# Modulation rows: bias handling, paired weight loads, and the schedule of the layer-0 FFN gate

A Trainium2 kernel in Tile, reviewed for correctness before it was run.

## The reference

~~~python
import math
import jax, jax.numpy as jnp
from jax import lax
import numpy as np
D_MODEL = 1024
BATCH = 1
SEQ = 512
DEPTH = 2
GRID_W = 64
CTX_LEN = 256
EPS = 1e-6
D_MIX = D_MODEL
A_WIDTH = D_MIX // 4
A_HEADS = 4
A_HEAD_DIM = A_WIDTH // A_HEADS
CHUNK = 128
B_WIDTH = D_MIX // 2
SSM_GROUP = 16
SSM_GROUPS = B_WIDTH // SSM_GROUP
SSM_STATE = 64
C_WIDTH = D_MIX - A_WIDTH - B_WIDTH
POOL_WINDOWS = (2, 4, 8, 16)
POOL_GROUP = C_WIDTH // len(POOL_WINDOWS)
D_IN = 2 * A_WIDTH + B_WIDTH + C_WIDTH
D_FF = ((-(-8 * D_MODEL // 3) + 255) // 256) * 256
kernel_name = "hybrid_gmlp_s5_pool_dit_prefix"
def rms_norm(x, g):
    xf = x.astype(jnp.float32)
    y = xf * lax.rsqrt(jnp.mean(xf * xf, axis=-1, keepdims=True) + EPS)
    return (y * g.astype(jnp.float32)).astype(x.dtype)
def layer_norm(x):
    xf = x.astype(jnp.float32)
    mu = jnp.mean(xf, axis=-1, keepdims=True)
    var = jnp.mean(jnp.square(xf - mu), axis=-1, keepdims=True)
    return ((xf - mu) * lax.rsqrt(var + EPS)).astype(x.dtype)
def modulate(h, shift, scale):
    return h * (1 + scale) + shift
def sincos_2d(rows, cols, dim):
    quarter = dim // 4
    omega = 1.0 / (10000.0 ** (jnp.arange(quarter, dtype=jnp.float32) / quarter))
    r = jnp.arange(rows, dtype=jnp.float32)[:, None] * omega
    cc = jnp.arange(cols, dtype=jnp.float32)[:, None] * omega
    er = jnp.concatenate([jnp.sin(r), jnp.cos(r)], axis=-1)
    ec = jnp.concatenate([jnp.sin(cc), jnp.cos(cc)], axis=-1)
    pe = jnp.concatenate([jnp.broadcast_to(er[:, None, :], (rows, cols, dim // 2)),
                          jnp.broadcast_to(ec[None, :, :], (rows, cols, dim // 2))], axis=-1)
    return pe.reshape(rows * cols, dim)
def spatial_gating(z, w_s, b_s):
    bsz, n, _ = z.shape
    z = jax.nn.gelu(z)
    u, v = jnp.split(z, 2, axis=-1)
    v = layer_norm(v.reshape(bsz, n // CHUNK, CHUNK, A_HEADS, A_HEAD_DIM))
    s = jnp.einsum('hpq,bkqhd->bkphd', w_s, v) + b_s.T[None, None, :, :, None]
    return u * s.reshape(bsz, n, A_WIDTH)
def ssm_discretize(lam_re, lam_im, log_dt, b_re, b_im):
    lam = lax.complex(lam_re.astype(jnp.float32), lam_im.astype(jnp.float32))
    dt = jnp.exp(log_dt.astype(jnp.float32))[:, None]
    lam_bar = jnp.exp(lam * dt)
    b = lax.complex(b_re.astype(jnp.float32), b_im.astype(jnp.float32))
    b_bar = ((lam_bar - 1.0) / lam)[..., None] * b
    return lam_bar, b_bar
def diag_scan(lam_bar, bu, h0, reverse):
    if h0 is not None:
        edge = bu.shape[1] - 1 if reverse else 0
        bu = bu.at[:, edge].add(lam_bar * h0)
    a = jnp.broadcast_to(lam_bar, bu.shape)
    def combine(e1, e2):
        a1, b1 = e1
        a2, b2 = e2
        return a1 * a2, a2 * b1 + b2
    _, h = lax.associative_scan(combine, (a, bu), reverse=reverse, axis=1)
    return h
def ssm_mixer(u_lat, u_ctx, lam_re, lam_im, log_dt, b_re, b_im, c_re, c_im, d, glu_w, glu_b, need_ctx):
    def groups(u):
        return u.reshape(u.shape[0], u.shape[1], SSM_GROUPS, SSM_GROUP).astype(jnp.float32)
    g_lat, g_ctx = groups(u_lat), groups(u_ctx)
    df = d.astype(jnp.float32)
    y_lat = df * g_lat
    y_ctx = df * g_ctx if need_ctx else None
    for k, reverse in enumerate((False, True)):
        lam_bar, b_bar = ssm_discretize(lam_re[k], lam_im[k], log_dt[k], b_re[k], b_im[k])
        cm = lax.complex(c_re[k].astype(jnp.float32), c_im[k].astype(jnp.float32))
        bu_ctx = jnp.einsum('blgh,gph->blgp', g_ctx.astype(jnp.complex64), b_bar)
        h_ctx = diag_scan(lam_bar, bu_ctx, None, reverse)
        h_end = h_ctx[:, 0] if reverse else h_ctx[:, -1]
        bu_lat = jnp.einsum('blgh,gph->blgp', g_lat.astype(jnp.complex64), b_bar)
        h_lat = diag_scan(lam_bar, bu_lat, h_end, reverse)
        y_lat = y_lat + jnp.einsum('ghp,blgp->blgh', cm, h_lat).real
        if need_ctx:
            y_ctx = y_ctx + jnp.einsum('ghp,blgp->blgh', cm, h_ctx).real
    def glu(y, dtype):
        g = jax.nn.gelu(y.reshape(y.shape[0], y.shape[1], B_WIDTH)).astype(dtype)
        return g * jax.nn.sigmoid(g @ glu_w + glu_b)
    out_lat = glu(y_lat, u_lat.dtype)
    out_ctx = glu(y_ctx, u_ctx.dtype) if need_ctx else None
    return out_lat, out_ctx
def window_mean(x, w):
    n = x.shape[-2]
    cs = jnp.cumsum(x.astype(jnp.float32), axis=-2)
    cs = jnp.concatenate([jnp.zeros_like(cs[..., :1, :]), cs], axis=-2)
    t = np.arange(n)
    lo = np.clip(t - w // 2, 0, n)
    hi = np.clip(t - w // 2 + w, 0, n)
    cnt = (hi - lo).astype(np.float32)[:, None]
    return ((jnp.take(cs, hi, axis=-2) - jnp.take(cs, lo, axis=-2)) / cnt).astype(x.dtype)
def pool_mixer(p, pool_w, pool_scale, rows):
    bsz, n, _ = p.shape
    outs = []
    for i, w in enumerate(POOL_WINDOWS):
        pg = p[..., i * POOL_GROUP:(i + 1) * POOL_GROUP]
        if rows is None:
            m = window_mean(pg, w)
        else:
            m = window_mean(pg.reshape(bsz, rows, GRID_W, POOL_GROUP), w).reshape(bsz, n, POOL_GROUP)
        outs.append((m - pg) @ pool_w[i])
    return jnp.concatenate(outs, axis=-1) * pool_scale
def mixing_sublayer(h_lat, h_ctx, rows, need_ctx, w_in, w_out, sgu_w, sgu_b,
                    lam_re, lam_im, log_dt, b_re, b_im, c_re, c_im, d, glu_w, glu_b,
                    pool_w, pool_scale):
    b_lo, b_hi = 2 * A_WIDTH, 2 * A_WIDTH + B_WIDTH
    z_lat = h_lat @ w_in
    if need_ctx:
        z_ctx = h_ctx @ w_in
        u_ctx = z_ctx[..., b_lo:b_hi]
    else:
        u_ctx = h_ctx @ w_in[:, b_lo:b_hi]
    a_lat = spatial_gating(z_lat[..., :b_lo], sgu_w, sgu_b)
    s_lat, s_ctx = ssm_mixer(z_lat[..., b_lo:b_hi], u_ctx, lam_re, lam_im, log_dt, b_re, b_im,
                             c_re, c_im, d, glu_w, glu_b, need_ctx)
    p_lat = pool_mixer(z_lat[..., b_hi:], pool_w, pool_scale, rows)
    m_lat = jnp.concatenate([a_lat, s_lat, p_lat], axis=-1) @ w_out
    m_ctx = None
    if need_ctx:
        a_ctx = spatial_gating(z_ctx[..., :b_lo], sgu_w, sgu_b)
        p_ctx = pool_mixer(z_ctx[..., b_hi:], pool_w, pool_scale, None)
        m_ctx = jnp.concatenate([a_ctx, s_ctx, p_ctx], axis=-1) @ w_out
    return m_lat, m_ctx
def swiglu(h, w_gate, w_up, w_down):
    return (jax.nn.silu(h @ w_gate) * (h @ w_up)) @ w_down
def setup_inputs(seed: int = 0) -> dict:
    key = jax.random.key(seed)
    ks = jax.random.split(key, 32)
    f32 = jnp.float32
    def nrm(k, shape, scale):
        return jax.random.normal(k, shape, f32) * scale
    lam_im0 = math.pi * jnp.arange(SSM_STATE, dtype=f32)
    return {
        "x": nrm(ks[0], (BATCH, SEQ, D_MODEL), 1.0),
        "c": nrm(ks[1], (BATCH, D_MODEL), 1.0),
        "ctx": nrm(ks[2], (BATCH, CTX_LEN, D_MODEL), 1.0),
        "c_ctx": nrm(ks[3], (D_MODEL,), 1.0),
        "w_mod": nrm(ks[4], (DEPTH, D_MODEL, 6 * D_MODEL), 0.5 * D_MODEL ** -0.5),
        "b_mod": nrm(ks[5], (DEPTH, 6 * D_MODEL), 0.02),
        "norm_mix_pre": 1.0 + nrm(ks[6], (DEPTH, D_MODEL), 0.1),
        "norm_mix_post": 1.0 + nrm(ks[7], (DEPTH, D_MODEL), 0.1),
        "norm_ffn_pre": 1.0 + nrm(ks[8], (DEPTH, D_MODEL), 0.1),
        "norm_ffn_post": 1.0 + nrm(ks[9], (DEPTH, D_MODEL), 0.1),
        "w_in": nrm(ks[10], (DEPTH, D_MODEL, D_IN), D_MODEL ** -0.5),
        "w_out": nrm(ks[11], (DEPTH, D_MIX, D_MODEL), D_MIX ** -0.5),
        "sgu_w": nrm(ks[12], (DEPTH, A_HEADS, CHUNK, CHUNK), CHUNK ** -0.5),
        "sgu_b": 1.0 + nrm(ks[13], (DEPTH, A_HEADS, CHUNK), 0.1),
        "ssm_lam_re": -0.5 + nrm(ks[14], (DEPTH, 2, SSM_GROUPS, SSM_STATE), 0.01),
        "ssm_lam_im": lam_im0 + nrm(ks[15], (DEPTH, 2, SSM_GROUPS, SSM_STATE), 0.01),
        "ssm_log_dt": jax.random.uniform(ks[16], (DEPTH, 2, SSM_GROUPS), f32,
                                         minval=math.log(1e-3), maxval=math.log(1e-1)),
        "ssm_b_re": nrm(ks[17], (DEPTH, 2, SSM_GROUPS, SSM_STATE, SSM_GROUP), (2 * SSM_GROUP) ** -0.5),
        "ssm_b_im": nrm(ks[18], (DEPTH, 2, SSM_GROUPS, SSM_STATE, SSM_GROUP), (2 * SSM_GROUP) ** -0.5),
        "ssm_c_re": nrm(ks[19], (DEPTH, 2, SSM_GROUPS, SSM_GROUP, SSM_STATE), SSM_STATE ** -0.5),
        "ssm_c_im": nrm(ks[20], (DEPTH, 2, SSM_GROUPS, SSM_GROUP, SSM_STATE), SSM_STATE ** -0.5),
        "ssm_d": nrm(ks[21], (DEPTH, SSM_GROUPS, SSM_GROUP), 1.0),
        "glu_w": nrm(ks[22], (DEPTH, B_WIDTH, B_WIDTH), B_WIDTH ** -0.5),
        "glu_b": nrm(ks[23], (DEPTH, B_WIDTH), 0.02),
        "pool_w": nrm(ks[24], (DEPTH, len(POOL_WINDOWS), POOL_GROUP, POOL_GROUP), POOL_GROUP ** -0.5),
        "pool_scale": 1.0 + nrm(ks[25], (DEPTH, C_WIDTH), 0.1),
        "ffn_w_gate": nrm(ks[26], (DEPTH, D_MODEL, D_FF), D_MODEL ** -0.5),
        "ffn_w_up": nrm(ks[27], (DEPTH, D_MODEL, D_FF), D_MODEL ** -0.5),
        "ffn_w_down": nrm(ks[28], (DEPTH, D_FF, D_MODEL), D_FF ** -0.5),
    }
def reference(x, c, ctx, c_ctx, w_mod, b_mod, norm_mix_pre, norm_mix_post, norm_ffn_pre, norm_ffn_post,
              w_in, w_out, sgu_w, sgu_b, ssm_lam_re, ssm_lam_im, ssm_log_dt, ssm_b_re, ssm_b_im,
              ssm_c_re, ssm_c_im, ssm_d, glu_w, glu_b, pool_w, pool_scale,
              ffn_w_gate, ffn_w_up, ffn_w_down):
    n_lat = x.shape[1]
    ROWS = n_lat // GRID_W
    x_lat = x + sincos_2d(ROWS, GRID_W, x.shape[-1]).astype(x.dtype)[None]
    x_ctx = ctx
    for i in range(DEPTH):
        need_ctx = i < DEPTH - 1
        mod_lat = jax.nn.silu(c) @ w_mod[i] + b_mod[i]
        mod_ctx = jax.nn.silu(c_ctx) @ w_mod[i] + b_mod[i]
        sh1, sc1, g1, sh2, sc2, g2 = [m[:, None, :] for m in jnp.split(mod_lat, 6, axis=-1)]
        csh1, csc1, cg1, csh2, csc2, cg2 = jnp.split(mod_ctx, 6, axis=-1)
        h_lat = modulate(rms_norm(x_lat, norm_mix_pre[i]), sh1, sc1)
        h_ctx = modulate(rms_norm(x_ctx, norm_mix_pre[i]), csh1, csc1)
        m_lat, m_ctx = mixing_sublayer(h_lat, h_ctx, ROWS, need_ctx, w_in[i], w_out[i], sgu_w[i], sgu_b[i],
                                       ssm_lam_re[i], ssm_lam_im[i], ssm_log_dt[i], ssm_b_re[i], ssm_b_im[i],
                                       ssm_c_re[i], ssm_c_im[i], ssm_d[i], glu_w[i], glu_b[i],
                                       pool_w[i], pool_scale[i])
        x_lat = x_lat + g1 * rms_norm(m_lat, norm_mix_post[i])
        f_lat = swiglu(modulate(rms_norm(x_lat, norm_ffn_pre[i]), sh2, sc2),
                       ffn_w_gate[i], ffn_w_up[i], ffn_w_down[i])
        x_lat = x_lat + g2 * rms_norm(f_lat, norm_ffn_post[i])
        if need_ctx:
            x_ctx = x_ctx + cg1 * rms_norm(m_ctx, norm_mix_post[i])
            f_ctx = swiglu(modulate(rms_norm(x_ctx, norm_ffn_pre[i]), csh2, csc2),
                           ffn_w_gate[i], ffn_w_up[i], ffn_w_down[i])
            x_ctx = x_ctx + cg2 * rms_norm(f_ctx, norm_ffn_post[i])
    return x_lat
_drawn_inputs = setup_inputs
def setup_inputs(seed=0):
    import zlib
    import numpy as np
    out = dict(_drawn_inputs(seed))
    spreads = {}
    factors = {'ctx': 200.0,
     'c_ctx': 200.0,
     'sgu_b': 3.196,
     'ssm_lam_re': 200.0,
     'ssm_log_dt': 68.384,
     'ssm_b_re': 85.88,
     'ssm_b_im': 87.616,
     'ssm_c_re': 93.376,
     'ssm_c_im': 94.368,
     'glu_b': 64.0,
     'pool_scale': 2.811,
     'ssm_lam_im': 21.744,
     'glu_w': 2.974}
    for name, (base, spread) in spreads.items():
        noise = np.random.default_rng([zlib.crc32(name.encode()), seed]).standard_normal(out[name].shape)
        drawn = base * np.exp(spread * noise) if base else spread * noise
        out[name] = __import__('jax').numpy.asarray(drawn.astype(out[name].dtype))
    for name, factor in factors.items():
        out[name] = (out[name] * factor).astype(out[name].dtype)
    return out
~~~

## The kernel before

This version passed the check below.

Parts that the change does not touch are left out, as marked.

~~~python
import math
from contextlib import ExitStack
from itertools import chain
import numpy as np
import concourse.bass as bass
import concourse.tile as tile
from concourse import mybir
from concourse._compat import with_exitstack
F32 = mybir.dt.float32
I32 = mybir.dt.int32
F32R = mybir.dt.float32r
AF = mybir.ActivationFunctionType
ALU = mybir.AluOpType
D = 1024
SEQ = 512
CTX = 256
DEPTH = 2
D_IN = 1280
D_FF = 2816
NF = D_FF // 128
G = 32
EPS = 1e-6
POOL_WINDOWS = (2, 4, 8, 16)
NCH = 96
NQ4 = 9
PRE_A = 3
FPB = 3
PI_DN = float(np.nextafter(np.float32(math.pi), np.float32(0)))
# ... lines 29 to 31 left out
SIN_SCALE = float(np.nextafter(np.float32(2 * math.pi), np.float32(0)))
MAGIC = float(1.5 * 2 ** 23)
MAGIC_EXP = MAGIC + 127.0
LN2_HI = 0.693359375
LN2_LO = math.log(2.0) - LN2_HI
def host_consts():
# ... lines 38 to 70 left out
    m01[:, 0] = 0.0
    jj = np.broadcast_to(np.arange(NCH, dtype=f), (128, NCH)).copy()
    return {"k_er": er, "k_ec": ec, "k_pl": pl, "k_pc": pc, "k_dm": dm, "k_par": par, "k_m01": m01, "k_j": jj,
            "k_id": np.eye(128, dtype=f)}
@with_exitstack
def tile_backbone(ctx, tc, A, out):
    nc = tc.nc
    V, S, GP, PE = nc.vector, nc.scalar, nc.gpsimd, nc.tensor
    dma = nc.sync.dma_start
    dmap = nc.gpsimd.dma_start
    PS = bass.MemoryType.PSUM
    cst = ctx.enter_context(tc.tile_pool(name="cst", bufs=1))
    big = ctx.enter_context(tc.tile_pool(name="big", bufs=5))
    wp = ctx.enter_context(tc.tile_pool(name="wp", bufs=2))
    q4p = ctx.enter_context(tc.tile_pool(name="q4p", bufs=NQ4))
    sp = ctx.enter_context(tc.tile_pool(name="sp", bufs=1))
    pp = ctx.enter_context(tc.tile_pool(name="pp", bufs=4, space=PS))
    dr = ctx.enter_context(tc.tile_pool(name="dr", bufs=1, space=bass.MemoryType.DRAM))
# ... lines 89 to 92 left out
    def q4(shape, dt=F32, s="q4"):
        return q4p.tile(shape, dt, tag="q4", name=nm(s))
    def f4(shape, s):
        return q4p.tile(shape, F32, tag="f4", name=nm(s), bufs=2)
    def bigt(shape, dt, s="big"):
        return big.tile(shape, dt, tag="big", name=nm(s))
    def acc():
        return pp.tile([128, 512], F32, tag="acc", bufs=3, name=nm("acc"))
    def aux():
        return pp.tile([128, 512], F32, tag="aux", bufs=3, name=nm("aux"))
    def prt():
        return pp.tile([128, 512], F32, tag="pr", bufs=1, name=nm("pr"))
    def mdt():
        return pp.tile([128, 512], F32, tag="md", bufs=1, name=nm("md"))
    last_v = [None]
    last_s = [None]
    last_pe = [None]
    def split(raw, hi, lo):
        S.copy(hi, raw)
        last_v[0] = V.tensor_sub(lo, raw, hi)
    def wblock(src, shape, tags=("whi", "wlo")):
        raw = wp.tile(shape, F32, tag="raw", name=nm("raw"), bufs=2)
        dma(raw, src)
        hi, lo = [wp.tile(shape, F32R, tag=t, name=nm("w"), bufs=2) for t in tags]
        split(raw, hi, lo)
        return hi, lo
    def mm3(ps, lhi, llo, rhi, rlo, start, stop):
        PE.matmul(ps, lhi, rhi, start=start, stop=False, skip_group_check=True)
        PE.matmul(ps, lhi, rlo, start=False, stop=False, skip_group_check=True)
        return PE.matmul(ps, llo, rhi, start=False, stop=stop, skip_group_check=True)
    def mm(ps, lhsT, rhs, start=True, stop=True, **k):
        return PE.matmul(ps, lhsT, rhs, start=start, stop=stop, skip_group_check=True, **k)
    def bc(ap, shape):
        return ap.to_broadcast(shape)
    ident = cst.tile([128, 128], F32, name="ident")
    dma(ident, A["k_id"])
    cr = f4([128, 1024], "cr")
    rows, vrow = cr[0:16, 128:256], cr[0:60, 0:128]
    dma(rows[0:8], A["c"].rearrange("b (k p) -> (b k) p", p=128))
    dma(rows[8:16], A["c_ctx"].rearrange("(k p) -> k p", p=128))
    dmask = cst.tile([128, 16], F32, name="dmask")
    par01 = cst.tile([128, 2], F32, name="par01")
    mask01 = cst.tile([128, 1, NCH], F32, name="mask01")
    mhalf = cst.tile([128, 1], F32, name="mhalf")
    V.memset(mhalf, -0.5)
    hpi = cst.tile([128, 1], F32, name="hpi")
    V.memset(hpi, 0.5 * math.pi)
    jrow = cst.tile([128, 1, NCH], F32, name="jrow")
    csil = cst.tile([128, 46], F32, name="csil")
    V.memset(csil, 0.0)
    ps = aux()
    PE.transpose(ps[:, :16], rows, ident[:16, :16])
    S.activation(csil[:, 0:16:2], ps[:, 0:8], AF.Silu)
    S.activation(csil[:, 1:16:2], ps[:, 8:16], AF.Silu)
    vecT = cst.tile([128, 60], F32, name="vecT")
    vecD = cst.tile([64, 4], F32, name="vecD")
    cols = [cst.tile([128, 4, 2, 8], F32, name=f"cols{l}") for l in range(DEPTH)]
    def rsq(ss, n, scale, more=None):
        t = sp.tile([128, 4], F32, tag="rs1", name=nm("rs1"), bufs=4)
        r = sp.tile([128, 4], F32, tag="rs2", name=nm("rs2"), bufs=8)
        if more is not None:
            GP.tensor_tensor(t[:, :n], ss, more, op=ALU.add)
            ss = t[:, :n]
        GP.tensor_scalar(t[:, :n], ss, scale, EPS, op0=ALU.mult, op1=ALU.add)
        GP.tensor_tensor(r[:, :n], t[:, :n], bc(mhalf, [128, n]), op=ALU.pow)
        return r
    def first_mod_loads():
        big_ = bigt([128, 3, 8, 256], F32, "wmod")
        where = {(0, 0): "rawm", (0, 1): "raw", (1, 0): "whi", (1, 1): "wlo", (2, 0): 0, (2, 1): 1, (3, 0): 2,
                 (3, 1): "rawm"}
        res = {}
        for (j, m), w in where.items():
            c_ = slice(1024 * m + 256 * j, 1024 * m + 256 * j + 256)
            if isinstance(w, int):
                t = big_[:, w]
                dma(t, A["w_mod"][0, :, c_].rearrange("(t p) c -> p t c", p=128))
                res[j, m] = [t[:, k] for k in range(8)]
            else:
                res[j, m] = []
                for h in range(2):
                    t = wp.tile([128, 4, 256], F32, tag=w, name=nm("wm"), bufs=2)
                    dma(t, A["w_mod"][0, 512 * h:512 * h + 512, c_].rearrange("(t p) c -> p t c", p=128))
                    res[j, m] += [t[:, k] for k in range(4)]
        return res
    def first_mod_sums(j, w, ps):
        p0 = 64 * (j // 2)
        for m in range(2):
            c0 = p0 + 32 * m
            o = ps[c0:c0 + 32, 256 * (j % 2):256 * (j % 2) + 256]
            b0 = 64 + 32 * m
            mm(o, bc(ident[b0:b0 + 1, b0:b0 + 1], [1, 32]), cr[b0:b0 + 1, 256 * j:256 * j + 256],
               start=True, stop=False, tile_position=(b0, c0))
            for k in range(8):
                mm(o, csil[:, 2 * k:2 * k + 32], w[j, m][k], start=False, stop=k == 7, tile_position=(0, c0))
    def first_mod(j, ps):
        p0 = 64 * (j // 2)
        M = sp.tile([128, 256], F32, tag="M", name=nm("M"), bufs=1)
        S.copy(M[:64], ps[p0:p0 + 64, 256 * (j % 2):256 * (j % 2) + 256])
        ps = acc()
        for h in range(2):
            PE.transpose(ps[:, 64 * h:64 * h + 64], M[:64, 128 * h:128 * h + 128], ident[:64, :64])
        pv = ps[:, :128].rearrange("p (h m r) -> p m r h", h=2, m=2)
        ks = slice(2 * j, 2 * j + 2)
        V.tensor_copy(cols[0][:, 1, :, ks], pv[:, 0, 0:2])
        V.scalar_tensor_tensor(cols[0][:, 0, :, ks], pv[:, 1, 0:2], 1.0,
                               bc(vecT[:, ks][:, None, :], [128, 2, 2]), op0=ALU.add, op1=ALU.mult)
    def mod_rows(l, m, res):
        ps = mdt()
        bm = wp.tile([1, 1024], F32, name=nm("bm"), tag="rawm", bufs=2)
        dma(bm, A["b_mod"][l:l + 1, m * 1024:(m + 1) * 1024])
        for j in range(4):
            mm(ps[32 * j:32 * j + 32, :256], bc(ident[0:1, 0:1], [1, 32]),
               bm[:, 256 * j:256 * j + 256], start=True, stop=False, tile_position=(0, 32 * j))
        for k in range(8):
            raw = wp.tile([128, 1024], F32, name=nm("wm"), tag="rawm", bufs=2)
            dma(raw, A["w_mod"][l, k * 128:(k + 1) * 128, m * 1024:(m + 1) * 1024])
            for j in range(4):
                mm(ps[32 * j:32 * j + 32, :256], csil[:, 2 * k:2 * k + 32], raw[:, 256 * j:256 * j + 256],
                   start=False, stop=k == 7, tile_position=(0, 32 * j))
            if k % 2 == 1:
                yield
        M = sp.tile([128, 256], F32, tag="M", name=nm("M"), bufs=1)
        S.copy(M, ps[:, :256])
        res.append(M)
    osel = cst.tile([128, 64], F32, name="osel")
    V.memset(osel, 0.0)
    V.memset(osel[:, 31:32], 1.0)
    def mod_rows_v(l, m, res, lanes):
        accs = [q4([128, 1024], s="macc") for _ in range(lanes)]
        for k in range(8):
            raw = wp.tile([128, 1024], F32, name=nm("wm"), tag="rawm", bufs=2)
            dma(raw, A["w_mod"][l, k * 128:(k + 1) * 128, m * 1024:(m + 1) * 1024])
            for r in range(lanes):
                c_ = csil[:, 2 * k + r:2 * k + r + 1]
                if k == 0:
                    V.tensor_scalar(accs[r], raw, c_, None, op0=ALU.mult)
                else:
                    V.scalar_tensor_tensor(accs[r], raw, c_, accs[r], op0=ALU.mult, op1=ALU.add)
            yield
        bm = wp.tile([1, 1024], F32, name=nm("bm"), tag="rawm", bufs=2)
        dma(bm, A["b_mod"][l:l + 1, m * 1024:(m + 1) * 1024])
        ps = mdt()
        for j in range(4):
            c_ = slice(256 * j, 256 * j + 256)
            mm(ps[32 * j:32 * j + 32, :256], bc(ident[0:1, 0:1], [1, 32]), bm[:, c_], start=True, stop=False,
               tile_position=(0, 32 * j))
        for r in range(lanes):
            for j in range(4):
                mm(ps[32 * j:32 * j + 32, :256], osel[:, 31 - r:63 - r], accs[r][:, 256 * j:256 * j + 256],
                   start=False, stop=r == lanes - 1, tile_position=(0, 32 * j))
        M = sp.tile([128, 256], F32, tag="M", name=nm("M"), bufs=1)
        S.copy(M, ps[:, :256])
        res.append(M)
    def mod_cols(l, m, q, npcol, lanes=None):
        res = []
        yield from mod_rows(l, m, res) if lanes is None else mod_rows_v(l, m, res, lanes)
        M = res[0]
        ps = mdt()
        for h in range(2):
            PE.transpose(ps[:, 128 * h:128 * h + 128], M[:, 128 * h:128 * h + 128], ident)
        pv = ps[:, :256].rearrange("p (h j r) -> p h j r", h=2, j=4)
        for r in range(2):
            o = cols[l][:, q, r, :].rearrange("p (j h) -> p h j", h=2)
            if npcol is None:
                V.tensor_copy(o, pv[:, :, :, r])
            else:
                V.scalar_tensor_tensor(o, pv[:, :, :, r], 1.0,
                                       vecT[:, npcol:npcol + 8].rearrange("p (j h) -> p h j", h=2),
                                       op0=ALU.add, op1=ALU.mult)
        yield
    gd = {}
    def mod_G(l, m, lanes=None):
        res = []
        yield from mod_rows(l, m, res) if lanes is None else mod_rows_v(l, m, res, lanes)
        g_ = dr.tile([2, 4, 256], F32, name=nm("gd"))
        for r in range(2):
            dmap(g_[r], res[0][r:128:32, :])
        gd[l, m] = g_
        yield
    def load_G(l, m, lanes):
        nb = q4([128, 1024], s="nb")
        w = A["norm_mix_post" if m == 2 else "norm_ffn_post"]
        dma(nb, w[l:l + 1, :].to_broadcast([128, 1024]))
        Gs = {}
        for r in lanes:
            Gs[r] = q4([128, 1024], s="G")
            dma(Gs[r], gd[l, m][r:r + 1].rearrange("r j c -> r (j c)").to_broadcast([128, 1024]))
            V.tensor_mul(Gs[r], Gs[r], nb)
        return Gs
    def drain(g):
        for _ in g:
            pass
    def sumsq(x, junk):
        ss = sp.tile([128, 4], F32, tag="ss", name=nm("ss"), bufs=8)
        S.activation(junk, x, AF.Square, accum_out=ss[:, 0:1])
        return ss[:, 0:1]
    def norm_tile(x, dg, junk):
        ss = sumsq(x, junk)
        r = rsq(ss, 1, 1.0 / D)
        S.activation(dg, ident, AF.Copy, scale=r[:, 0:1])
    def to_hT(l, sub, pr, xs, dg, hhi, hlo, k2s=range(4), pair=None):
        lane = 1 if pr == 0 else 0
        for k2 in k2s:
            ps = (mdt if k2 % 2 else prt)() if pair is None else acc()
            for kk in range(2):
                for i in range(2):
                    k = 2 * k2 + kk
                    mm(ps[:, 256 * kk + 128 * i:256 * kk + 128 * i + 128],
                       xs[i][:, 128 * k:128 * k + 128], dg[i])
            if pair is not None:
                h32 = pair[(3 * k2 + pr) % 2]
                for kk in range(2):
                    k = 2 * k2 + kk
                    last_s[0] = S.activation(h32[:, kk], ps[:, 256 * kk:256 * kk + 256], AF.Identity,
                                             scale=cols[l][:, 2 * sub, lane, k:k + 1],
                                             bias=cols[l][:, 2 * sub + 1, lane, k:k + 1])
                o = (slice(None), slice(2 * k2, 2 * k2 + 2), slice(256 * pr, 256 * pr + 256))
                V.tensor_copy(hhi[o], h32)
                last_v[0] = V.tensor_sub(hlo[o], h32, hhi[o])
                continue
            for kk in range(2):
                k = 2 * k2 + kk
                h32 = sp.tile([128, 384], F32, tag="h32", name=nm("h32"), bufs=2)[:, 0:256]
                S.activation(h32, ps[:, 256 * kk:256 * kk + 256], AF.Identity,
                             scale=cols[l][:, 2 * sub, lane, k:k + 1],
                             bias=cols[l][:, 2 * sub + 1, lane, k:k + 1])
                o = (slice(None), k, slice(256 * pr, 256 * pr + 256))
                V.tensor_copy(hhi[o], h32)
                V.tensor_sub(hlo[o], h32, hhi[o])
    xd = {}
    ssm = {}
    def ssm_params():
        ldt = sp.tile([128, 5], F32, tag="ldt", name="ldt")
        dma(ldt[:, 0:1], A["ssm_log_dt"].rearrange("l k (g o) -> (l k g) o", o=1))
        raw = q4([128, 8, 64], s="praw")
        lre, lim = raw[:, 0], raw[:, 1]
        dma(lre, A["ssm_lam_re"].rearrange("l k g p -> (l k g) p"))
        dma(lim, A["ssm_lam_im"].rearrange("l k g p -> (l k g) p"))
        yield
        W = q4([128, 14, 64], s="pwork")
        R = q4([128, 6, 64], s="pres")
# ... lines 334 to 391 left out
        PT = cst.tile([128, 8, 2, G], F32, name="PT")
        for b0, b1, dst in ((0, 4, slice(0, 8, 2)), (4, 6, slice(1, 8, 6))):
            ps = aux()
            for i in range(b0, b1):
                dup = q4([128, 2, 64], s="dup")
                V.tensor_copy(dup, R[:, i:i + 1, :].to_broadcast([128, 2, 64]))
                PE.transpose(ps[:, 128 * (i - b0):128 * (i - b0) + 128],
                             dup.rearrange("p a b -> p (a b)"), ident)
            pv = ps[:, :128 * (b1 - b0)].rearrange("p (i l k g) -> p i l k g", l=2, k=2, g=G)
            for kd in range(2):
# ... lines 402 to 405 left out
        PW = cst.tile([128, 6, 2, G], F32, name="PW")
# ... lines 407 to 421 left out
        ssm["lam"], ssm["q"], ssm["turn"], ssm["r8"] = lam, (PT[:, 2], PT[:, 5:7]), PT[:, 1], r8
        yield
    def cmul(o, a_, b_, t):
        shape = list(o.shape)
# ... lines 426 to 441 left out
    def ssm_prep(l, Br, Cr, bufs=None):
# ... lines 443 to 447 left out
        def par(pair, gs):
            return pair[0][:, l, gs], pair[1][:, :, l, gs]
        cmul(v16(bb), v16(Br), par(ssm["q"], slice(0, G)), tmp.rearrange("p a g c -> p a (g c)")
             .rearrange("p a (g h) -> p a g h", h=16))
        for i in range(2):
            ps = prt()
            for blk in range(4):
                PE.transpose(ps[:, 128 * blk:128 * blk + 128], Cr[:, i, blk].rearrange("p k q -> p (k q)"), ident)
            S.activation(Cc[:, i], ps, AF.Copy, scale=(1.0, -1.0)[i])
        yield
        ng = 4 if bufs is None else 8
        def tmps(n):
            return tmp[:, :, :ng, :n]
        def last_step(T, p):
            for g in range(ng):
# ... lines 463 to 465 left out
                S.activation(t_.rearrange("p i (m h) -> p i m h", h=16), src, AF.Copy, scale=pr_)
                for i, c_ in ((0, ni_), (1, pi_)):
                    V.scalar_tensor_tensor(dst[:, i].rearrange("p m h -> p (m h)"),
                                           src[:, 1 - i].rearrange("p m h -> p (m h)"), c_, t_[:, i],
                                           op0=ALU.mult, op1=ALU.add)
        def sl(T, a_, b_):
# ... lines 472 to 477 left out
        for g0 in range(0, G, ng):
            gs = slice(g0, g0 + ng)
            blk = g0 // 8
            bbar = v16(bb)[:, :, gs]
            Cb = v16(Cc)[:, :, gs]
            for b4 in range(ng // 4):
                Tt = q4([128, 2, 4, NCH], s="Tt")
                g4 = slice(g0 + 4 * b4, g0 + 4 * b4 + 4)
                f1 = Tt[:, 0]
                V.tensor_tensor(Tt[:, 1], bc(jrow, [128, 4, NCH]),
                                bc(ssm["turn"][:, l, g4][:, :, None], [128, 4, NCH]), op=ALU.mult)
                V.tensor_scalar(f1, Tt[:, 1], MAGIC, None, op0=ALU.add)
                V.scalar_tensor_tensor(f1, f1, MAGIC, Tt[:, 1], op0=ALU.subtract, op1=ALU.subtract)
# ... lines 491 to 493 left out
                T_ = dr.tile([128, 2 * 4 * NCH], F32, name=nm("Td"))
                Td[l, g0 // 4 + b4] = T_
                dmap(T_, Tt.rearrange("p i g c -> p (i g c)"))
            yield
            X = buf(0, "X")
            for i in range(2):
                S.copy(X[:, i, :, 0, :], bbar[:, i])
            cmul(sl(X, 1, 2), bbar, par(lam[1], gs), tmps(16))
            cmul(sl(X, 2, 4), sl(X, 0, 2), par(lam[2], gs), tmps(32))
            yield
            if l == 0:
                last_step(X, lam[4])
            else:
                cmul(sl(X, 4, 8), sl(X, 0, 4), par(lam[4], gs), tmps(64))
            yield
            XF = buf(1, "XF")
            for i in range(2):
                S.copy(XF[0:64, i], X[0:64, i, :, ::-1, :])
            for b4 in range(ng // 4):
                Et = q4([128, 8, 2, 64], s="Et")
                for k, T in ((0, XF), (1, X)):
                    rows = slice(64 * k, 64 * k + 64)
                    ps = prt() if l else aux()
                    for i in range(2):
                        for gg in range(4):
                            o = 64 * (2 * gg + i)
                            PE.transpose(ps[:, o:o + 64],
                                         T[rows, i, 4 * b4 + gg].rearrange("p m h -> p (m h)"),
                                         ident[rows, rows])
                    S.copy(Et[:, :, k], ps.rearrange("p (a q) -> p a q", q=64))
                E_ = dr.tile([128, 1024], F32, name=nm("Ed"))
                Ed[l, g0 // 4 + b4] = E_
                inst = dmap(E_, Et.rearrange("p a k q -> p (a k q)"))
                ssm.setdefault("late", inst)
            yield
            Y = buf(2, "Y")
            cmul(sl(Y, 0, 1), Cb, par(lamc[1], gs), tmps(16))
            cmul(sl(Y, 1, 2), sl(Y, 0, 1), par(lamc[1], gs), tmps(16))
            cmul(sl(Y, 2, 4), sl(Y, 0, 2), par(lamc[2], gs), tmps(32))
            yield
            if l == 0:
                last_step(Y, lamc[4])
            else:
                cmul(sl(Y, 4, 8), sl(Y, 0, 4), par(lamc[4], gs), tmps(64))
            if g0 % 8 == 0:
                Fd[l, blk] = dr.tile([128, 2, 8, 128], F32, name=nm("Fd"))
                Kd[l, blk] = dr.tile([8, 16, 240], F32, name=nm("Kd"))
            gl = slice(g0 % 8, g0 % 8 + ng)
            for i in range(2):
                S.copy(XF[64:128, i], Y[64:128, i, :, ::-1, :])
            for rows, T in ((slice(0, 64), Y), (slice(64, 128), XF)):
                dmap(Fd[l, blk][rows, :, gl], T[rows].rearrange("p i g m h -> p i g (m h)"))
            yield
            kl = q4([128, 2, 240], s="klag")
            nr = 16 * ng
            for half in range(2):
# ... lines 550 to 553 left out
                for i in range(2):
                    for j in range(ng // 2):
                        c0 = 16 * g0 + 32 * j
                        lh, jr, g2 = bb[:, i, c0:c0 + 32], slice(32 * j, 32 * j + 32), slice(2 * j, 2 * j + 2)
                        if half == 0:
                            jobs.append((2 * i, pv[jr, :, 0:16], lh, Cb[:, i, g2, :], i == 0, False, (0, 32 * j)))
                            jobs.append((2 * i + 1, pv[jr, :, 16:128], lh[0:64],
                                         Y[0:64, i, g2, 0:7, :].rearrange("p g m h -> p g (m h)"),
# ... lines 562 to 592 left out
    def mix_A(l, ps, i, wsT, mac, uv):
        vn, a_ = uv[:, 256:512], uv[:, 0:256]
        S.activation(uv, ps, AF.Gelu_apprx_tanh)
        bst = sp.tile([128, 4, 6], F32, tag="bst", name=nm("bst"), bufs=2)
        bag = sp.tile([128, 4, 2], F32, tag="bag", name=nm("bag"), bufs=2)
# ... lines 598 to 668 left out
    def ssm_FT(l, bt, Tw):
# ... lines 670 to 672 left out
        if hb == 0:
            T_ = q4([128, 8, 128], s="T")
# ... lines 675 to 706 left out
    def ssm_y(l, bt, U, FT, S_, yst, g_):
# ... lines 708 to 718 left out
        yd = dr.tile([8, 16, 4, nc_], F32, name=nm("yd"))
# ... lines 720 to 731 left out
    def mixing(l, hhi, hlo, small, filler):
# ... lines 733 to 743 left out
        def z_B(m):
# ... lines 745 to 751 left out
            zd = dr.tile([8, 16, 8, NCH], F32, name=nm("zd"))
# ... lines 753 to 757 left out
        for m in range(1 if lat_only else 4):
            z_B(m)
            if m == 0:
                ET = load_ET(l, 0, zslot[:, 3840:4864], zslot[:, 4864:5632])
# ... lines 762 to 825 left out
        FT = ssm_FT(l, 0, Tw)
        def y_of(bt):
            ssm_y(l, bt, Ub(bt), FT, t768[3 + bt % 2], ysts[bt % 4], gr[bt // 2])
        for bt in range(8):
# ... lines 830 to 836 left out
            if bt >= 1:
                y_of(bt - 1)
                FT = ssm_FT(l, bt, Tw)
# ... lines 840 to 845 left out
        with tc.high_priority(offset=0):
# ... lines 847 to 851 left out
            for q in range(4):
                oh, ol = [gT[:, i, q, 8 * c0:].rearrange("p (c t) -> p c t", t=8) for i in range(2)]
                S.copy(oh, graw[q])
                V.tensor_sub(ol, graw[q], oh)
        next(op)
# ... lines 857 to 860 left out
        with tc.high_priority(offset=0):
            gw = [wblock(glu[:, :, 256 * mh:256 * mh + 256], [128, 4, 256]) for mh in range(2)]
            jobs = [(m, h) for m in range(4) for h in range(2)]
            for j0 in range(0, 8, 3):
                pss = {}
                for ks in (range(3), (3,)):
                    for m, h in jobs[j0:j0 + 3]:
                        if (m, h) not in pss:
                            pss[m, h] = aux()
                        hi, lo = gw[m // 2]
                        c_ = slice(128 * (m % 2), 128 * (m % 2) + 128)
                        o = slice(tok0 + nh * h, tok0 + nh * h + nh)
                        for k in ks:
                            mm3(pss[m, h][:, :nh], hi[:, k, c_], lo[:, k, c_], gT[:, 0, k, o], gT[:, 1, k, o],
                                k == 0, k == 3)
                for m, h in jobs[j0:j0 + 3]:
                    o = slice(tok0 + nh * h, tok0 + nh * h + nh)
                    cs = slice(nh // 8 * h, nh // 8 * h + nh // 8)
                    sg = q4([128, 512], s="sg")[:, :nh]
                    S.activation(sg, pss[m, h][:, :nh], AF.Sigmoid,
                                 bias=vecT[:, 32 + 4 * l + m:33 + 4 * l + m])
                    sv = sg.rearrange("p (c t) -> p c t", t=8)
                    V.tensor_mul(sv, sv, graw[m][:, cs])
                    S.copy(mb[:, 0, m, o], sg)
                    V.tensor_sub(mb[:, 1, m, o], sg, mb[:, 0, m, o])
        return op.send(mb)
# ... lines 887 to 892 left out
    def sums():
        t = sp.tile([128, 6, 2], F32, tag="sss", name=nm("ss"), bufs=2)
        return [t[:, i] for i in range(6)]
    def out_proj(l, mac, Gs):
# ... lines 897 to 901 left out
        def run(rnd, h, pss, ks=order):
            def one(i, k, w):
                o = slice(128 * i, 128 * i + 128)
                t_, c_ = src[k]
                mm3(pss[i], t_[:, 0, c_, o], t_[:, 1, c_, o], w[0][:, k % 2], w[1][:, k % 2],
                    k == order[0], k == order[-1] + 1)
            last = {}
            for n, k in enumerate(ks):
                w = wblock(w_out[:, k:k + 2, 512 * h:512 * h + 512], [128, 2, 512])
                if ks[-1] == order[-1] and n >= len(ks) - 2 and h == 1:
                    last[k] = last[k + 1] = w
                    continue
                for kk in range(2):
                    for i in rnd:
                        one(i, k + kk, w)
            for i in rnd:
                for k, w in last.items():
# ... lines 919 to 922 left out
        run(list(pss0), 0, pss0, order[:2])
        mb = yield
        for n in range(4):
            src[2 + n] = (mb, n)
# ... lines 927 to 937 left out
        for rnd, h in ((tiles, 0), (tiles[:half], 1), (tiles[half:], 1)):
# ... lines 939 to 944 left out
            for i in rnd:
                square(pss[i], sq[i], h)
                c_ = slice(512 * h, 512 * h + 512)
                V.tensor_mul(ut[:, i, c_], pss[i], Gs[1 if i < 2 else 0][:, c_])
                if h == 0:
                    continue
                xt = xts[i]
                residual(xt, ut[:, i], sq[i])
                xo = dr.tile([128, 1024], F32, name=nm("xd"))
# ... lines 954 to 957 left out
                if i % 2 == 1:
                    to_hT(l, 1, i // 2, (xts[i - 1], xts[i]), (dg[i - 1], dg[i]), *h2)
        yield h2
    def ffn(l, h2, filler):
        lat_only = l == DEPTH - 1
# ... lines 963 to 972 left out
        for pi, (f0, nf) in enumerate(parts):
            for f in range(f0, f0 + nf):
# ... lines 975 to 987 left out
                for (whi, wlo), (o, n), ps in jobs:
                    if True:
                        for k in range(8):
                            mm3(ps[:, :n], whi[:, k], wlo[:, k], h2[0][:, k, o:o + n], h2[1][:, k, o:o + n],
                                k == 0, k == 7)
                for (o, n), p1, p2 in zip(pieces, pg, pu):
                    sg = f4([128, 512], "fsg")
                    S.activation(sg[:, :n], p1[:, :n], AF.Silu)
                    V.tensor_mul(sg[:, :n], sg[:, :n], p2[:, :n])
                    S.copy(act[0][:, fl, o:o + n], sg[:, :n])
                    last_v[0] = V.tensor_sub(act[1][:, fl, o:o + n], sg[:, :n], act[0][:, fl, o:o + n])
                if f >= 1:
# ... lines 1000 to 1005 left out
            def product(i, f, w, ps):
                o = slice(128 * i, 128 * i + 128)
                mm3(ps, act[0][:, f, o], act[1][:, f, o], w[0][:, f % 2], w[1][:, f % 2], f == 0, f == nf - 1)
            def run(rnd, h, pss):
# ... lines 1010 to 1016 left out
            def add(i, h, ps):
                d = mt[:, i, 512 * h:512 * h + 512]
                if pi == 0:
                    S.copy(d, ps)
                else:
                    V.tensor_add(d, d, ps)
# ... lines 1023 to 1029 left out
            for rnd, h in rounds:
                pss = {i: (acc if i in tiles[:min(3, half)] else aux)() for i in rnd}
                if last and h == 1:
                    for i in rnd:
                        xts[i] = q4([128, 1024], s="xt")
                        dma(xts[i], xd[i])
                    if rnd[0] == tiles[0]:
                        ws = [block(f, 1, ("rawm", "rawm") if f == 4 else ("whi", "wlo")) for f in range(0, nf, 2)]
                    for f in range(nf):
                        product(rnd[0], f, ws[f // 2], pss[rnd[0]])
                else:
                    run(rnd, h, pss)
                for i in rnd:
                    add(i, h, pss[i])
                    if last:
                        c_ = slice(512 * h, 512 * h + 512)
                        square(mt[:, i, c_], sq[i], h)
                        V.tensor_mul(mt[:, i, c_], mt[:, i, c_], Gs[1 if i < 2 else 0][:, c_])
                    if last and h == 1:
                        xt = xts[i]
                        if lat_only:
                            r = rsq(sq[i][:, 0:1], 1, 1.0 / D, more=sq[i][:, 1:2])
                            for hf in range(2):
                                c_ = slice(512 * hf, 512 * hf + 512)
                                V.scalar_tensor_tensor(xt[:, c_], mt[:, i, c_], r[:, 0:1], xt[:, c_],
                                                       op0=ALU.mult, op1=ALU.add)
                                dma(out[0, 128 * (i - 2):128 * (i - 2) + 128, c_], xt[:, c_])
                            continue
                        residual(xt, mt[:, i], sq[i])
                        xo = dr.tile([128, 1024], F32, name=nm("xd"))
# ... lines 1060 to 1076 left out
    for m in range(2):
        dmas(cr[64 + 32 * m:65 + 32 * m, :], A["b_mod"][0:1, 1024 * m:1024 * m + 1024])
    for n_, r0, w in (("norm_mix_pre", 0, 16), ("norm_ffn_pre", 16, 16), ("glu_b", 32, 8),
                      ("pool_scale", 40, 4), ("sgu_b", 44, 8), ("ssm_d", 52, 8)):
# ... lines 1081 to 1099 left out
    V.tensor_copy(er[:, 512:1024].rearrange("p (r q) -> p r q", q=64),
                  cr[0:16, 768:776].unsqueeze(2).broadcast_to([16, 8, 64]))
    PE.transpose(ps[:, :60], vrow, ident[:60, :60])
    V.tensor_copy(vecT, ps[:, :60])
    PE.transpose(ps[0:64, 64:124], vrow[:, 64:128], ident[:60, :60])
    V.tensor_copy(vecD, ps[0:64, 120:124])
    dg = q4([128, 6, 128], s="dg")
    with tc.issue_after(ssm["mark"].ins):
        for i in range(6):
            if i >= 2:
                t = i - 2
                ps = aux()
                mm(ps, er[:, 512 + 128 * t:640 + 128 * t], er[:, 0:512])
                V.tensor_add(xall[:, i, 0:512], xall[:, i, 0:512], ps)
                V.tensor_add(xall[:, i, 512:1024], xall[:, i, 512:1024], ect)
            norm_tile(xall[:, i], dg[:, i], f4([128, 1024], "jk"))
    bg.append(ssm_prep(0, *BC0, bufs=bigt([128, 6, 1024], F32, "pz")))
    bgstep(6)
    hh = [bigt([128, 8, 768], F32R, "h") for _ in range(2)]
    with tc.high_priority(offset=600):
        fps = mdt()
        h32s = f4([128, 2, 2, 256], "h32s")
        for j in range(4):
            first_mod_sums(j, wm0, fps)
            first_mod(j, fps)
            for pr in range(3):
                to_hT(0, 0, pr, (xall[:, 2 * pr], xall[:, 2 * pr + 1]), (dg[:, 2 * pr], dg[:, 2 * pr + 1]), *hh, k2s=(j,),
                      pair=[h32s[:, 0], h32s[:, 1]])
    with tc.issue_after(last_v[0].ins), tc.issue_after(last_s[0].ins):
        bgstep(2)
    small = load_small(0)
    for i in range(6):
        if i < 2:
            xd[i] = A["ctx"][0, 128 * i:128 * i + 128, :]
            continue
        xd[i] = dr.tile([128, 1024], F32, name=nm("xd"))
        with tc.issue_after(ssm["late"].ins):
            dmap(xd[i], xall[:, i])
    bgstep(6)
    for l in range(DEPTH):
        lat_only = l == DEPTH - 1
        lanes = (0,) if lat_only else (0, 1)
        if l == 1:
            small = load_small(1)
        mods = iter(())
        if l == 0:
            mods = chain(mod_cols(l, 3, 3, None), mod_cols(l, 4, 2, 16 + 8 * l), mod_G(l, 2), mod_G(l, 5))
        def mfill(n):
            if l == 0:
                for _ in range(n):
                    with tc.issue_after(last_pe[0].ins):
                        next(mods, None)
        h2 = mixing(l, hh[0], hh[1], small, mfill)
        if l == 0:
            ssm["l2"] = True
            bg.append(ssm_prep(1, *prep_load(1)))
            mq = chain(mod_cols(1, 0, 1, None, 2), mod_cols(1, 1, 0, 8, 2), mod_cols(1, 3, 3, None, 1),
                       mod_cols(1, 4, 2, 24, 1), mod_G(1, 2, 1), mod_G(1, 5, 1))
        def filler(where):
            if l == 0:
                if where == "end":
                    bgstep(1000)
                    drain(mq)
                    return
                with tc.issue_after(last_v[0].ins):
                    bgstep(2)
                    for _ in range(2 if where == "down" else 1):
                        next(mq, None)
        ffn(l, h2, filler)
        if l == 0:
            hh = hnext
_INS = ["x", "c", "ctx", "c_ctx", "w_mod", "b_mod", "norm_mix_pre", "norm_mix_post", "norm_ffn_pre",
        "norm_ffn_post", "w_in", "w_out", "sgu_w", "sgu_b", "ssm_lam_re", "ssm_lam_im", "ssm_log_dt",
        "ssm_b_re", "ssm_b_im", "ssm_c_re", "ssm_c_im", "ssm_d", "glu_w", "glu_b", "pool_w", "pool_scale",
        "ffn_w_gate", "ffn_w_up", "ffn_w_down"]
_OUTS = [((1, 512, 1024), "float32")]
def kernel(**inputs):
    import concourse.bacc as _bacc
    from concourse.bass_utils import run_bass_kernel_spmd as _run
    nc = _bacc.Bacc("TRN2", target_bir_lowering=False, num_devices=1)
    arrays, args = {}, {}
    named = {n: np.ascontiguousarray(inputs[n]) for n in _INS}
    named.update(host_consts())
    for name, a in named.items():
        arrays[f"in_{name}_dram"] = a
        args[name] = nc.dram_tensor(f"in_{name}_dram", a.shape, mybir.dt.from_np(a.dtype),
                                    kind="ExternalInput").ap()
    outs = []
    for i, (shape, dtype) in enumerate(_OUTS):
        dt = mybir.dt.from_np(np.dtype(dtype))
        outs.append(nc.dram_tensor(f"out_{i}_dram", shape, dt, kind="ExternalOutput").ap())
    with tile.TileContext(nc, schedule_with_timeline_sim=True) as tc:
        tile_backbone(tc, args, outs[0])
    r = _run(nc, [arrays], core_ids=[0])
    return r.results[0]["out_0_dram"]
~~~

## The change

The change takes the modulation bias out of the PSUM accumulation. The bias rows go by DMA into a zeroed `M` tile and are added by the vector engine as the sums leave PSUM, which saves four small matmuls and a `rawm` slot per modulation. `mod_rows` now loads its weight blocks in pairs and multiplies the later block of each pair first. The layer-0 FFN gate (`mod_G(0, 5)`) moves from the mixing phase to the head of the FFN filler queue, in its vector-engine form.

~~~diff
--- before.py
+++ after.py
@@ -195,25 +195,29 @@
         ks = slice(2 * j, 2 * j + 2)
         V.tensor_copy(cols[0][:, 1, :, ks], pv[:, 0, 0:2])
         V.scalar_tensor_tensor(cols[0][:, 0, :, ks], pv[:, 1, 0:2], 1.0,
                                bc(vecT[:, ks][:, None, :], [128, 2, 2]), op0=ALU.add, op1=ALU.mult)
+    def bias_rows(l, m, lanes):
+        M = sp.tile([128, 256], F32, tag="M", name=nm("M"), bufs=1)
+        GP.memset(M, 0.0)
+        for r in range(lanes):
+            dma(M[r:128:32, :], A["b_mod"][l, m * 1024:(m + 1) * 1024].rearrange("(j c) -> j c", j=4))
+        return M
     def mod_rows(l, m, res):
         ps = mdt()
-        bm = wp.tile([1, 1024], F32, name=nm("bm"), tag="rawm", bufs=2)
-        dma(bm, A["b_mod"][l:l + 1, m * 1024:(m + 1) * 1024])
-        for j in range(4):
-            mm(ps[32 * j:32 * j + 32, :256], bc(ident[0:1, 0:1], [1, 32]),
-               bm[:, 256 * j:256 * j + 256], start=True, stop=False, tile_position=(0, 32 * j))
-        for k in range(8):
-            raw = wp.tile([128, 1024], F32, name=nm("wm"), tag="rawm", bufs=2)
-            dma(raw, A["w_mod"][l, k * 128:(k + 1) * 128, m * 1024:(m + 1) * 1024])
-            for j in range(4):
-                mm(ps[32 * j:32 * j + 32, :256], csil[:, 2 * k:2 * k + 32], raw[:, 256 * j:256 * j + 256],
-                   start=False, stop=k == 7, tile_position=(0, 32 * j))
-            if k % 2 == 1:
-                yield
-        M = sp.tile([128, 256], F32, tag="M", name=nm("M"), bufs=1)
-        S.copy(M, ps[:, :256])
+        for k in range(0, 8, 2):
+            raw = [wp.tile([128, 1024], F32, name=nm("wm"), tag="rawm", bufs=2) for _ in range(2)]
+            for kk in range(2):
+                dma(raw[kk], A["w_mod"][l, (k + kk) * 128:(k + kk + 1) * 128, m * 1024:(m + 1) * 1024])
+            if k == 2:
+                M = bias_rows(l, m, 2)
+            for kk in (1, 0):
+                for j in range(4):
+                    mm(ps[32 * j:32 * j + 32, :256], csil[:, 2 * (k + kk):2 * (k + kk) + 32],
+                       raw[kk][:, 256 * j:256 * j + 256], start=k == 0 and kk == 1, stop=k == 6 and kk == 0,
+                       tile_position=(0, 32 * j))
+            yield
+        V.tensor_add(M, ps[:, :256], M)
         res.append(M)
     osel = cst.tile([128, 64], F32, name="osel")
     V.memset(osel, 0.0)
     V.memset(osel[:, 31:32], 1.0)
@@ -228,21 +232,15 @@
                     V.tensor_scalar(accs[r], raw, c_, None, op0=ALU.mult)
                 else:
                     V.scalar_tensor_tensor(accs[r], raw, c_, accs[r], op0=ALU.mult, op1=ALU.add)
             yield
-        bm = wp.tile([1, 1024], F32, name=nm("bm"), tag="rawm", bufs=2)
-        dma(bm, A["b_mod"][l:l + 1, m * 1024:(m + 1) * 1024])
+        M = bias_rows(l, m, lanes)
         ps = mdt()
-        for j in range(4):
-            c_ = slice(256 * j, 256 * j + 256)
-            mm(ps[32 * j:32 * j + 32, :256], bc(ident[0:1, 0:1], [1, 32]), bm[:, c_], start=True, stop=False,
-               tile_position=(0, 32 * j))
         for r in range(lanes):
             for j in range(4):
                 mm(ps[32 * j:32 * j + 32, :256], osel[:, 31 - r:63 - r], accs[r][:, 256 * j:256 * j + 256],
-                   start=False, stop=r == lanes - 1, tile_position=(0, 32 * j))
-        M = sp.tile([128, 256], F32, tag="M", name=nm("M"), bufs=1)
-        S.copy(M, ps[:, :256])
+                   start=r == 0, stop=r == lanes - 1, tile_position=(0, 32 * j))
+        V.tensor_add(M, ps[:, :256], M)
         res.append(M)
     def mod_cols(l, m, q, npcol, lanes=None):
         res = []
         yield from mod_rows(l, m, res) if lanes is None else mod_rows_v(l, m, res, lanes)
@@ -1142,9 +1140,9 @@
         if l == 1:
             small = load_small(1)
         mods = iter(())
         if l == 0:
-            mods = chain(mod_cols(l, 3, 3, None), mod_cols(l, 4, 2, 16 + 8 * l), mod_G(l, 2), mod_G(l, 5))
+            mods = chain(mod_cols(l, 3, 3, None), mod_cols(l, 4, 2, 16 + 8 * l), mod_G(l, 2))
         def mfill(n):
             if l == 0:
                 for _ in range(n):
                     with tc.issue_after(last_pe[0].ins):
@@ -1152,9 +1150,9 @@
         h2 = mixing(l, hh[0], hh[1], small, mfill)
         if l == 0:
             ssm["l2"] = True
             bg.append(ssm_prep(1, *prep_load(1)))
-            mq = chain(mod_cols(1, 0, 1, None, 2), mod_cols(1, 1, 0, 8, 2), mod_cols(1, 3, 3, None, 1),
+            mq = chain(mod_G(0, 5, 2), mod_cols(1, 0, 1, None, 2), mod_cols(1, 1, 0, 8, 2), mod_cols(1, 3, 3, None, 1),
                        mod_cols(1, 4, 2, 24, 1), mod_G(1, 2, 1), mod_G(1, 5, 1))
         def filler(where):
             if l == 0:
                 if where == "end":
~~~

## The check

The check is the build for the chip, then a run in the instruction-level simulator with its race detector on. The run must end, and the outputs must be finite and agree with the reference within bounds. The ways it can end:

A. it passes
B. a data race: two accesses to the same memory (SBUF, PSUM or DRAM) that nothing orders, a PSUM bank conflict among them
C. a semaphore race: a wait that different increments can meet, or an increment or clear that is not ordered with a wait and can change what the wait sees
D. deadlock or hang: instructions wait on each other for ever, whether the build finds the cycle, the simulator stops, or the run times out
E. NaN or inf turns up in an output or on the way
F. wrong values: finite, but they differ from the reference by more than the check allows
G. a read of memory that was never written or still holds another tile's data, or an access out of bounds
H. the build refuses the kernel: no space, an operand or instruction that the hardware rules do not allow, or a check of the builder such as low-precision accumulation
I. the chip stops the program with an error

## The review, before the run

**`rawm` slots (bufs=2) in `mod_rows`.** This place deserves the least trust. Each trip now holds two tiles at once, and `for kk in (1, 0)` means `raw[0]` is not freed until `raw[1]` has arrived and been used.
- Trip k=0 fills both slots. The four matmuls on `raw[1]` free one slot and the four on `raw[0]` free the other. The next pair then follows, so a chain alone in the tag makes progress.
- The old `[1, 1024]` `bm` tile no longer takes a slot.
- The visible foreign users are `first_mod_loads`, consumed before the loop over layers, `mod_rows_v`, and the `f == 4` block in the last FFN part. `first_mod_loads` does not have that dependence, and the other two come after the `rawm` tiles of `mod_rows` in the code. Parts of `mixing` are not shown, so some doubt stays.

**PSUM groups.** In `mod_rows` the first matmul issued per j has k=0, kk=1, and `start=k == 0 and kk == 1` is true only there. The last has k=6, kk=0, which matches `stop`.
- The four j outputs sit in separate 32-partition quadrants. The Trainium skill's "PSUM — Partial Sum Buffer" page says a first matmul clears bits per bank and quadrant, so the four starts do not disturb each other.
- In `mod_rows_v`, `start=r == 0` replaces the bias start. With lanes=1, start and stop fall on the same matmul.
- All 128 partitions by 256 columns are written before the add.

**Indices.** `csil[:, 2*(k+kk):2*(k+kk)+32]` ends at 46 at most, the tile's width. `raw[kk]` holds rows `(k+kk)*128`, so weights and conditioning match. k takes 0, 2, 4, 6, so `M` is always bound. There are still four yields.

**`M` (bufs=1).** GP memsets the whole tile, SP writes rows r, r+32, r+64 and r+96, V adds in place, then PE or `dmap` reads.
- Every access is to a tracked tile and each step overlaps the step before it, so memset, DMA, add and read are ordered.
- `M` is now taken at k=2 instead of at the end. The preceding `M` has had its transposes or `dmap` traced by then, and the chain is sequential, so no second `M` is needed while one is held.
- `M[r:128:32, :]` is [4, 256], and the rearranged 1024-element bias is also [4, 256]. The partition stride is in dim 0, and the same slice already served as a DMA source.

**Rows without bias.** Only the values in rows `r + 32*j` are used later. With lanes=1, row 1 becomes zero instead of the bias. It feeds lane-1 columns and `g_[1]` of layer 1, where the FFN and residuals are latent-only. For layer-1 m=0 and m=1 both lanes are still requested.

**Operand rules.** `V.tensor_add(M, ps[:, :256], M)` has one PSUM input and one SBUF input, which the vector engine accepts. GP touches only SBUF.

**`mod_G(0, 5, 2)` in `mq`.** It takes 9 `next` calls (8 in the weight loop, then the row store), and only after them does `gd[0, 5]` exist.
- In `ffn`, `Gs` is used only under `last`. With 22 f blocks, one call per "up" step and two per "down" step, 9 calls pass well before the last part.
- A `load_G` at the head of `ffn` would be a KeyError. Those lines are not shown, but holding gate tiles from the nine `q4` slots that long is unlikely.
- `cols[1]` for the next layer's `to_hT` now needs 27 calls instead of 18. The "end" drain, or the many "down" calls, should cover it.
- The q4 peak per step is unchanged, since the old head of `mq` also used two accumulators.
- `mods` shrinks from 20 to 15 steps in the same order, so `mod_G(0, 2)` is ready no later than before.

**Numerics.** The bias is added last instead of first, the K blocks are summed in a swapped order, and one gate is formed by fp32 multiply-adds. These are rounding-level changes. No new uninitialised read appears: `csil` and `osel` are zero-filled and `M` is memset.

Chances: A 84%, B 2%, C 1%, D 5%, E 1%, F 2%, G 2%, H 2%, I 1%.

Forecast: A

## The result

The version passed the check. It also gave the right result on a Trainium2 chip.

## Which parts matter

Each of these was run through the same check:

- the change without its part at lines 242 to 244 (from `start=False, stop=r == lanes - 1, tile_position=(0, 32 * j))`) of the kernel before: read memory that it had not written, or went out of bounds ("RuntimeError: Attempt to read data for psum tensor md_755_5335 (id: 210) accessed memory that's potentially conflicting with /   - md_700_4936 (line 106, id: 197)")

## Why

The version passed the check and gave the right result on a Trainium2 chip. One run with a part left out decides the most delicate point. The other points rest on the pass and on reading the code.

**The opening matmul in `mod_rows_v`.** Before the change, the bias matmuls carried `start=True`, and the `osel` matmuls all had `start=False`. The change deletes the bias matmuls, so something else must open each group.
- The new line `start=r == 0, stop=r == lanes - 1` does it. For each j, the first matmul into its 32-partition block opens the group, and with `lanes` equal to 1 the same matmul closes it.
- `mdt()` has `bufs=1`, so every `md` tile after the first reuses one bank that earlier `md` tiles have written.
- The run that kept the old lines 242 to 244 had no opening matmul here. It stopped with "Attempt to read data for psum tensor md_755_5335 (id: 210) accessed memory that's potentially conflicting with", naming an older `md` tile. An accumulating matmul that takes in the old bytes explains this.
- That run also kept the old `M` allocation and `S.copy`. The message names only PSUM tensors, so it points to the flag. It does not test the bias add by itself.

**The opening matmul in `mod_rows`.** The loop `for kk in (1, 0)` makes the block k=0, kk=1 the first for every j, and `start=k == 0 and kk == 1` matches it. The last is k=6, kk=0, and `stop` matches that. Had `start` stayed on kk=0, the first product would have met the older tile's bytes, and the later opening matmul would have discarded that product (not run).

**The two `rawm` slots.** One trip holds both slots. The four matmuls on `raw[1]` read only that block and `csil` and write the `md` bank, and the four on `raw[0]` come next in code. Both slots then come free without needing the finished result of that modulation. The old `bm` tile no longer asks for a slot. A third tile of this tag loaded before those matmuls would need a slot whose readers come later in the code (not run).

**The `M` tile (`bufs=1`).** `GP.memset(M, 0.0)`, the bias DMAs, `V.tensor_add(M, ps[:, :256], M)` and the later reader touch one tracked tile, so Tile orders those that overlap.
- The generators in each `chain` run one after another. The previous `M` therefore has its transposes or `dmap` in the code before `bias_rows` takes the next one.
- The memset matters because the bias fills only rows `r:128:32`, while the add reads all 128. Without it the add would read rows that nothing has written in this tile (not run).

**The moved gate.** `mod_G(0, 5, 2)` sets `gd[0, 5]` on its ninth `next`, after eight weight trips. A `load_G` for it traced earlier would raise a KeyError. The build succeeded, so the order holds, though the line that loads it is left out.

**Values.** With `lanes` equal to 1, row 1 loses its bias, but those calls are layer 1 with m from 2 to 5, which the reference needs only for the latent lane, lane 0. The remaining differences are in the order of fp32 sums and, for the moved gate, in the engine that forms the products.

The evidence does not test the paired loads, the memset or the moved gate separately. It also shows no timing, so whether the change is faster is unknown.

## On a chip

Little is left open for the values, because this version also gave the right result on a Trainium2 chip; nothing shown gives its speed there. The variant with the old flags was stopped by the simulator, but the Trainium skill's PSUM page says that the chip does not guard these accumulation rules, so there it could give wrong numbers without an error (not run).

## The review in hindsight

The forecast was right. The step that decided it was checking, after the bias matmuls went away, which matmul now opens each PSUM group: "`start=r == 0` replaces the bias start". The run with that part left out, which also kept the old `M` lines, points to this flag as needed.

The review said of the `rawm` slots that this place "deserves the least trust", and argued well that a pair frees itself. No run tests that point separately, and the only part shown to matter is the PSUM flag. The review explained why four starts in one bank do not disturb each other. It did not say what a missing start would do: `mdt()` has one buffer, so the sums would begin on an earlier tile's bytes.

One more look would have narrowed the slot worry. After the change, in the code shown, `mod_rows` is called only from the three generators in `mods`, at layer 0 during mixing. The FFN fillers all pass `lanes` and take `mod_rows_v`, which takes one `rawm` tile per trip.

The count of nine `next` calls before `gd[0, 5]` exists is correct. The remaining doubt about `load_G` came from lines that are left out.

## What to carry to other kernels

When a change removes the matmul that opened a PSUM accumulation, find the new first matmul for every output block that has a bank and quadrant to itself, and check that its start flag is true there and nowhere later in that group. Here each block has its own 32-partition quadrant; groups open at once in one bank and quadrant cannot each carry a start, because the second clears the first one's bits. Do the same when the order of the contraction blocks is swapped. In a tag with one buffer, a missing start can make the sum meet an earlier tile's data, as the message from the run with the old flags indicates.
